# A change to a kernel

A Trainium2 kernel in Tile for eight cores. Each change is traced through the code before it is run; then its result is given, and at the end why.

## The inputs

From the reference program:

~~~python
D_MODEL = 1024
BATCH = 1
SEQ = 1024
DEPTH = 1
PLE_DIM = 256
MIX_WIDTH = D_MODEL
POOL_WIDTH = MIX_WIDTH // 2
POOL_WINDOWS = (2, 4, 8, 16)
N_POOL_GROUPS = len(POOL_WINDOWS)
POOL_GROUP = POOL_WIDTH // N_POOL_GROUPS
HEAD_DIM = 64
ATTN_WIDTH = MIX_WIDTH - POOL_WIDTH
N_Q_HEADS = ATTN_WIDTH // HEAD_DIM
N_KV_HEADS = 2
GQA_GROUP = N_Q_HEADS // N_KV_HEADS
KV_WIDTH = N_KV_HEADS * HEAD_DIM
IN_WIDTH = POOL_WIDTH + ATTN_WIDTH + 2 * KV_WIDTH
WINDOW = 128
BLOCK = 128
D_FF = 4 * D_MODEL
LN_EPS = 1e-5
DEEPNORM_ALPHA = (2 * DEPTH) ** 0.25
DEEPNORM_BETA = (8 * DEPTH) ** -0.25
NEG_INF = -1e30
kernel_name = "hymba_pool_swa_deepnorm_layer"
_drawn_inputs = setup_float32
def setup_float32(seed: int = 0) -> dict:
    key = jax.random.key(0)
    ks = jax.random.split(key, 16)
    f32 = jnp.float32
    def nrm(k, shape, std):
        return jax.random.normal(k, shape, f32) * std
    return {
        "x": nrm(ks[0], (BATCH, SEQ, D_MODEL), 1.0),
        "p": nrm(ks[1], (DEPTH, BATCH, SEQ, PLE_DIM), 1.0),
        "w_in": nrm(ks[2], (DEPTH, D_MODEL, IN_WIDTH), D_MODEL ** -0.5),
        "w_pool": nrm(ks[3], (DEPTH, N_POOL_GROUPS, POOL_GROUP, POOL_GROUP), POOL_GROUP ** -0.5),
        "pool_scale": 1.0 + nrm(ks[4], (DEPTH, POOL_WIDTH), 0.1),
        "attn_sinks": nrm(ks[5], (DEPTH, N_Q_HEADS), 0.5),
        "w_out": nrm(ks[6], (DEPTH, MIX_WIDTH, D_MODEL), MIX_WIDTH ** -0.5 * DEEPNORM_BETA),
        "ln1_g": 1.0 + nrm(ks[7], (DEPTH, D_MODEL), 0.05),
        "ln1_b": nrm(ks[8], (DEPTH, D_MODEL), 0.02),
        "w_ff1": nrm(ks[9], (DEPTH, D_MODEL, D_FF), D_MODEL ** -0.5),
        "w_ff2": nrm(ks[10], (DEPTH, D_FF, D_MODEL), D_FF ** -0.5 * DEEPNORM_BETA),
        "ln2_g": 1.0 + nrm(ks[11], (DEPTH, D_MODEL), 0.05),
        "ln2_b": nrm(ks[12], (DEPTH, D_MODEL), 0.02),
        "w_ple": nrm(ks[13], (DEPTH, PLE_DIM, D_MODEL), PLE_DIM ** -0.5),
        "w_ple_gate": nrm(ks[14], (DEPTH, D_MODEL, D_MODEL), D_MODEL ** -0.5),
        "b_ple_gate": nrm(ks[15], (DEPTH, D_MODEL), 0.02),
    }
def setup_float32(seed=0):
    import zlib
    import numpy as np
    out = dict(_drawn_inputs(seed))
    spreads = {}
    factors = {'attn_sinks': 8.0, 'ln1_b': 3.163, 'ln2_b': 3.22, 'b_ple_gate': 8.0}
    for name, (base, spread) in spreads.items():
        noise = np.random.default_rng([zlib.crc32(name.encode()), seed]).standard_normal(out[name].shape)
        drawn = base * np.exp(spread * noise) if base else spread * noise
        out[name] = __import__('jax').numpy.asarray(drawn.astype(out[name].dtype))
    for name, factor in factors.items():
        out[name] = (out[name] * factor).astype(out[name].dtype)
    return out
def setup_inputs():
    return {k: jnp.asarray(v).astype(jnp.bfloat16) for k, v in setup_float32(0).items()}
~~~

## The kernel

This version passes the check below.

~~~python
import contextlib
import ml_dtypes
import numpy as np
import concourse.bass as bass
from concourse import mybir
from concourse.libnrt import (
    PhysicalAddress,
    get_dma_mask_from_physical,
    logical_to_physical_core_id,
)
BF = mybir.dt.bfloat16
F32 = mybir.dt.float32
ALU = mybir.AluOpType
ACTF = mybir.ActivationFunctionType
AX = mybir.AxisListType
ENG = mybir.EngineType
ALPHA = 2.0 ** 0.25
EPS = 1e-5
WINDOWS = (2, 4, 8, 16)
CHUNKS = (4, 4)
SPLIT = ((0, 80), (80, 48))
BIG = 1.0e32
def input_shard_spec():
    return {
        "p": (None, None, ("core_a", "core_b", "hbm"), None),
        "w_ff1": (None, None, "hbm"),
        "w_ff2": (None, "hbm", None),
    }
def _tables():
    q = np.arange(128)[:, None]
    k = np.arange(256)[None, :]
    dist = (q + 128 - k).astype(np.float64)
    ok = (dist >= 0) & (dist < 128)
    t1 = np.zeros((8, 128, 256), np.float64)
    rec = np.zeros((8, 66), np.float32)
    for r in range(8):
        pos = r * 128 - 128 + k
        t1[r] = np.where(ok & (pos >= 0), dist, BIG)
        t = r * 128 + np.arange(16)
        for g, w in enumerate(WINDOWS):
            rec[r, 16 * g : 16 * g + 16] = 1.0 / np.minimum(t + 1, w)
        rec[r, 64] = float(r > 0)
    t1 = t1.astype(ml_dtypes.bfloat16).view(np.uint16)
    rec = np.ascontiguousarray(np.broadcast_to(rec[:, None, :], (8, 128, 66))).view(np.uint16)
    return np.concatenate([t1, rec], axis=2).view(ml_dtypes.bfloat16)
def kernel(tc, ins, outs):
    nc = tc.nc
    out = outs[0]
    x = ins["x"][0]
    groups = [list(range(8))]
    t1_d = nc.inline_tensor(_tables(), name="band_tab")
    with (
        tc.tile_pool(name="w", bufs=1) as wp,
        tc.tile_pool(name="a", bufs=1) as ap_,
        tc.tile_pool(name="ps", bufs=8, space=bass.MemoryType.PSUM) as pp,
        contextlib.ExitStack() as fstack,
        tc.manual_schedule(engines={ENG.PE, ENG.Activation, ENG.DVE, ENG.SP, ENG.Pool}),
    ):
        fp_ = fstack.enter_context(tc.tile_pool(name="f", bufs=1))
        def fb(shape, dt, name):
            return fp_.tile(shape, dt, name=name)
        def sb(shape, dt, name):
            return ap_.tile(shape, dt, name=name)
        def bank(shape=(128, 512), dt=F32, name="bk"):
            return pp.tile(list(shape), dt, name=name, tag="bk")
        nc.scalar.preload_act_table_set("natural_log_exp_and_others")
        zz = sb([128, 512], BF, "zz")
        nc.vector.memset(zz[:], 0.0)
        ident = sb([128, 128], BF, "ident")
        nc.gpsimd.memset(ident[:], 0.0)
        nc.gpsimd.affine_select(
            out=ident[:], in_=ident[:], pattern=[[-1, 128]], compare_op=ALU.not_equal, fill=1.0, base=0,
            channel_multiplier=1,
        )
        gat = [sb([n, 7, 1024], BF, f"gat{i}") for i, (_, n) in enumerate(SPLIT)]
        sink16 = sb([128, 8], BF, "sink16")
        nc.gpsimd.dma_start(sink16[:], ins["attn_sinks"][0].partition_broadcast(128))
        vrow = fb([44, 128], BF, "vrow")
        for i, n in enumerate(["ln1_g", "ln1_b", "ln2_g", "ln2_b"]):
            nc.gpsimd.dma_start(vrow[8 * i : 8 * i + 8, :], ins[n][0].rearrange("(k p) -> k p", p=128))
        nc.gpsimd.dma_start(vrow[32:36, :], ins["pool_scale"][0].rearrange("(k p) -> k p", p=128))
        brow = sb([80, 1024], BF, "brow")
        prow = sb([128, 256], BF, "prow")
        nc.gpsimd.dma_start(prow[:], ins["p"][0, 0])
        kTp = fb([128, 2, 2, 256], BF, "kTp")
        nc.gpsimd.memset(kTp[:], 0.0)
        ones = sb([128, 128], BF, "ones")
        nc.gpsimd.memset(ones[:], 1.0 / 1024.0)
        epst = sb([128, 1], F32, "epst")
        nc.gpsimd.memset(epst[:], EPS)
        hP = sb([128, 8, 128], BF, "hP")
        crow = sb([16, 8, 128], BF, "crow")
        prc = [sb([128, 8, n], BF, f"prc{i}") for i, (_, n) in enumerate(SPLIT)]
        cstack = contextlib.ExitStack()
        cc = cstack.enter_context(
            tc.collective(
                replica_groups=groups, shared_outs=[hP[:], prc[0][:], prc[1][:], gat[0][:], gat[1][:]], sems=5 + sum(CHUNKS)
            )
        )
        def pair_send(dst, src, sem, after=None):
            for arm in tc.SwitchCoreId([ENG.Pool], n=128):
                me = int(arm) % 128
                peer = PhysicalAddress.from_phys(me ^ 1)
                cc.remote_dma(
                    dst, src, remote_sem=sem, pid=peer.pnc, routing_id=peer.rid,
                    dma_engine_mask=get_dma_mask_from_physical(me, me ^ 1),
                )
            if after is not None:
                after()
            cc.wait_inc(sem, 16, acquire=[dst])
        wsrc = ins["w_in"][0].rearrange("(k p) n -> p k n", p=128)
        wkv = fb([128, 8, 256], BF, "wkv")
        nc.sync.dma_start(wkv[:], wsrc[:, :, 1024:1280])
        sp_pid = nc.partition_id(engines=[ENG.SP, ENG.Activation])
        nc.scalar.dma_start(vrow[36:44, :], ins["b_ple_gate"][0].rearrange("(k p) -> k p", p=128))
        xo = fb([128, 1024], BF, "xo")
        xh = fb([128, 1024], BF, "xh")
        nc.sync.dma_start(xo[:], x[bass.ds(sp_pid * 128, 128), :])
        nc.sync.dma_start(xh[:], x[bass.ds(((sp_pid + 7) % 8) * 128, 128), :])
        wq = [fb([128, 8, 256], BF, f"wq{jj}") for jj in range(2)]
        nc.sync.dma_start(wq[0][:], wsrc[:, :, 512:768])
        tab = fb([128, 388], BF, "tab")
        nc.sync.dma_start(tab[:], t1_d[bass.ds(sp_pid, 1), :, :].squeeze(0))
        dmt = tab[:, 0:256]
        recs = tab[:, 256:384].bitcast(F32).rearrange("p (g t) -> p g t", g=4)
        flag = tab[:, 384:386].bitcast(F32)
        nc.sync.dma_start(wq[1][:], wsrc[:, :, 768:1024])
        wu = fb([128, 8, 512], BF, "wu")
        nc.sync.dma_start(wu[:], wsrc[:, :, 0:512])
        wpool = wp.tile([128, 4, 128], BF, name="wpool")
        nc.sync.dma_start(wpool[:], ins["w_pool"][0].rearrange("g c d -> c g d"))
        wos = ins["w_out"][0]
        wo = [wp.tile([128, 4, 1024], BF, name=f"wo{i}") for i in range(2)]
        for i in (1, 0):
            nc.sync.dma_start(wo[i][:], wos[512 * i : 512 * i + 512, :].rearrange("(k p) n -> p k n", p=128))
        wpl = wp.tile([128, 2, 1024], BF, name="wpl")
        nc.sync.dma_start(wpl[:], ins["w_ple"][0].rearrange("(k p) n -> p k n", p=128))
        wgv = ins["w_ple_gate"][0].rearrange("(k p) n -> p k n", p=128)
        w1s = ins["w_ff1"][0].rearrange("(k p) n -> p k n", p=128)
        w1 = [[wp.tile([128, 2, 1024], BF, name=f"w1_{h}_{i}") for i in range(4)] for h in range(2)]
        def w1_load(h, i):
            nc.sync.dma_start(w1[h][i][:], w1s[:, 2 * i : 2 * i + 2, 1024 * h : 1024 * h + 1024])
        for h, i in ((0, 0), (0, 1), (0, 2), (0, 3), (1, 0)):
            w1_load(h, i)
        for k in range(2):
            nc.sync.dma_start(w1[1][1][:, k : k + 1, :], w1s[:, 2 + k : 3 + k, 1024:2048])
        w2s = ins["w_ff2"][0].rearrange("(k p) n -> p k n", p=128)
        w2 = [wp.tile([128, 16, 256], BF, name=f"w2_{i}") for i in range(4)]
        wg = wp.tile([128, 8, 1024], BF, name="wg")
        def warm(n, wk=None):
            wk = wk or bank(name="wk")
            for _ in range(n):
                nc.tensor.matmul(wk[:], zz[:, 0:128], zz[:], start=True, stop=True)
        warm(9)
        sid = fb([128, 8, 128], BF, "sid")
        for h in range(8):
            nc.vector.tensor_scalar_mul(sid[:, h, :], ident[:], -(2.0 ** -(h + 1)))
        xT = sb([128, 8, 256], BF, "xT")
        vt = fb([128, 2, 128], BF, "vt")
        def xpose(half, src):
            ts = slice(128 * half, 128 * half + 128)
            for c in range(2):
                tp = bank((128, 4, 128), BF, "tp")
                for k in range(4):
                    kk = 4 * c + k
                    nc.tensor.transpose(tp[:, k, :], src[:, 128 * kk : 128 * kk + 128], ident[:])
                if c:
                    nc.scalar.activation(xT[:, 4:8, ts], tp[:], ACTF.Copy)
                else:
                    nc.vector.tensor_copy(xT[:, 0:4, ts], tp[:])
        def vproj(h):
            for k in range(8):
                nc.tensor.matmul(
                    bkv[:, h, :], xT[:, k, 128 * h : 128 * h + 128], wkv[:, k, 128:256],
                    start=(k == 0), stop=(k == 7),
                )
        def kproj(h):
            ts = slice(128 * h, 128 * h + 128)
            bkk = bank((128, 128), F32, "bkk")
            for k in range(8):
                nc.tensor.matmul(bkk[:], wkv[:, k, 0:128], xT[:, k, ts], start=(k == 0), stop=(k == 7))
            return bkk
        def kcopy(h, bkk):
            ts = slice(128 * h, 128 * h + 128)
            for kv in range(2):
                for a in range(2):
                    src = bkk[64 * kv : 64 * kv + 64, :]
                    dst = kTp[64 * a : 64 * a + 64, kv, a, ts]
                    if h:
                        nc.scalar.activation(dst, src, ACTF.Copy)
                    else:
                        nc.vector.tensor_copy(dst, src)
        sk = sb([128, 4, 2], F32, "sk")
        nc.vector.tensor_copy(sk[:], sink16[:].rearrange("p (j g) -> p j g", g=2))
        nsk = sb([128, 4, 2], F32, "nsk")
        nc.vector.tensor_scalar_mul(nsk[:], sk[:], -1.0)
        nm = sb([128, 4, 2], F32, "nm")
        P = [fb([128, 2, 2, 256], BF, f"P{jj}") for jj in range(2)]
        den = sb([128, 4, 2], F32, "den")
        snk = sb([128, 4, 2], F32, "snk")
        rinv = sb([128, 4, 2], F32, "rinv")
        PT = [fb([128, 2, 2, 2, 128], BF, f"PT{jj}") for jj in range(2)]
        qT = [fb([128, 2, 128], BF, f"qT{jj}") for jj in range(2)]
        mixA = [sb([128, 2, 128], BF, f"mixA{jj}") for jj in range(2)]
        mixP = [sb([128, 2, 128], BF, f"mixP{jj}") for jj in range(2)]
        wgf = wg[:].rearrange("p k n -> p (k n)").bitcast(F32)
        us, *ws = [wgf[:, 576 * i : 576 * i + 576].rearrange("p (g t) -> p g t", g=4) for i in range(5)]
        dS = wgf[:, 2880:3392].rearrange("p (g t) -> p g t", g=4)
        vT = sb([128, 44], F32, "vT")
        dT = fb([128, 4, 128], BF, "dT")
        scs = []
        def qproj(jj):
            bkq = bank((128, 2, 128), F32, "bkq")
            for a in range(2):
                j = 2 * jj + a
                for k in range(8):
                    nc.tensor.matmul(
                        bkq[:, a, :], wq[jj][:, k, 128 * a : 128 * a + 128], xT[:, k, 128:256],
                        start=(k == 0), stop=(k == 7),
                    )
            return bkq
        def qcopy(jj, bkq):
            nc.scalar.activation(qT[jj][:], bkq[:], ACTF.Copy, scale=0.125)
        def sbias(jj):
            for j in (2 * jj, 2 * jj + 1):
                sc = bank((128, 2, 256), F32, "sc")
                for g in range(2):
                    nc.tensor.matmul(
                        sc[:, g, :], sid[:, 2 * j + g, :], dmt, start=(g == 0), stop=False, skip_group_check=True
                    )
                scs.append(sc)
        def scores(jj):
            for a in range(2):
                nc.tensor.matmul(
                    scs[2 * jj + a][:], qT[jj][:, a, :], kTp[:, jj], start=False, stop=True, skip_group_check=True
                )
        def smax_max(j):
            nc.vector.tensor_reduce(nm[:, j, :], scs[j][:], axis=AX.X, op=ALU.max, negate=True)
            nc.vector.tensor_tensor(nm[:, j, :], nm[:, j, :], nsk[:, j, :], op=ALU.min)
        def smax_exp(j, gs=(0, 1)):
            for g in gs:
                nc.scalar.activation(
                    P[j // 2][:, j % 2, g, :], scs[j][:, g, :], ACTF.Exp, bias=nm[:, j, g : g + 1],
                    accum_out=den[:, j, g : g + 1],
                )
        def smax_sink(jj):
            js = slice(2 * jj, 2 * jj + 2)
            nc.vector.tensor_add(snk[:, js, :], sk[:, js, :], nm[:, js, :])
            nc.scalar.activation(snk[:, js, :], snk[:, js, :], ACTF.Exp)
        def smax_den(js):
            nc.vector.tensor_add(den[:, js, :], den[:, js, :], snk[:, js, :])
        def smax_rinv(js):
            nc.vector.reciprocal(rinv[:, js, :], den[:, js, :])
        def smax_scale(j, gs=(0, 1)):
            for g in gs:
                nc.vector.tensor_scalar_mul(P[j // 2][:, j % 2, g, :], P[j // 2][:, j % 2, g, :], rinv[:, j, g : g + 1])
        def ptrans(jj, engs):
            for h in range(2):
                tp = bank((128, 2, 2, 128), BF, "tpP")
                for a in range(2):
                    for g in range(2):
                        nc.tensor.transpose(tp[:, g, a, :], P[jj][:, a, g, 128 * h : 128 * h + 128], ident[:])
                if engs[h]:
                    nc.scalar.activation(PT[jj][:, h], tp[:], ACTF.Copy)
                else:
                    nc.vector.tensor_copy(PT[jj][:, h], tp[:])
        def attv(jj):
            av = bank((128, 2, 128), F32, "av")
            for h in range(2):
                for g in range(2):
                    nc.tensor.matmul(
                        av[64 * g : 64 * g + 64], vt[:, h, 64 * jj : 64 * jj + 64], PT[jj][:, h, g],
                        start=(h == 0), stop=(h == 1), skip_group_check=True,
                    )
            nc.scalar.activation(mixA[jj][:], av[:], ACTF.Copy)
        def uproj(c):
            bu = bank((128, 2, 144), F32, "bu")
            for g in range(2):
                gg = 2 * c + g
                for k in range(8):
                    nc.tensor.matmul(
                        bu[:, g, :], wu[:, k, 128 * gg : 128 * gg + 128], xT[:, k, 112:256],
                        start=(k == 0), stop=(k == 7),
                    )
            return bu
        def ucopy(c, bu):
            gs = slice(2 * c, 2 * c + 2)
            nc.scalar.activation(us[:, gs, 0:16], bu[:, :, 0:16], ACTF.Copy, scale=flag)
            nc.scalar.activation(us[:, gs, 16:144], bu[:, :, 16:144], ACTF.Copy)
        def wsum(c, eng):
            src = us
            for i in range(4):
                lo = max(2 * c, i)
                if lo >= 2 * c + 2:
                    break
                n, f = 1 << i, 2 << i
                gs = slice(lo, 2 * c + 2)
                eng.tensor_tensor(
                    ws[i][:, gs, f:144], src[:, gs, f:144], src[:, gs, f - n : 144 - n], op=ALU.add
                )
                src = ws[i]
        def pooled(c):
            for g in (2 * c, 2 * c + 1):
                nc.vector.scalar_tensor_tensor(
                    dT[:, g, 16:128], ws[g][:, g, 32:144], 1.0 / WINDOWS[g], us[:, g, 32:144],
                    op0=ALU.mult, op1=ALU.subtract,
                )
                nc.vector.tensor_mul(dS[:, g, 0:16], ws[g][:, g, 16:32], recs[:, g, :])
            gs = slice(2 * c, 2 * c + 2)
            nc.vector.tensor_sub(dT[:, gs, 0:16], dS[:, gs, 0:16], us[:, gs, 16:32])
        def ymix(c):
            yps = [bank((128, 128), F32, "yp") for _ in range(2)]
            for g in range(2):
                nc.tensor.matmul(yps[g][:], wpool[:, 2 * c + g, :], dT[:, 2 * c + g, :], start=True, stop=True)
            for g in range(2):
                sc_ap = vT[:, 32 + 2 * c + g : 33 + 2 * c + g]
                if c and g:
                    nc.vector.tensor_scalar_mul(mixP[c][:, g, :], yps[g][:], sc_ap)
                else:
                    nc.scalar.activation(mixP[c][:, g, :], yps[g][:], ACTF.Copy, scale=sc_ap)
        xpose(1, xo)
        xpose(0, xh)
        bk1 = kproj(1)
        kcopy(1, bk1)
        bk0 = kproj(0)
        kcopy(0, bk0)
        bq0 = qproj(0)
        qcopy(0, bq0)
        sbias(0)
        scores(0)
        smax_max(0)
        smax_exp(0, (0,))
        bq1 = qproj(1)
        qcopy(1, bq1)
        smax_exp(0, (1,))
        smax_max(1)
        smax_exp(1)
        smax_sink(0)
        sbias(1)
        tpv = bank((128, 44), BF, "tpv")
        nc.tensor.transpose(tpv[:], vrow[:], ident[0:44, 0:44])
        scores(1)
        bkv = bank((128, 2, 128), F32, "bkv")
        vproj(1)
        vproj(0)
        nc.vector.tensor_copy(vT[:], tpv[:])
        smax_max(2)
        smax_exp(2)
        smax_max(3)
        smax_sink(1)
        smax_exp(3)
        smax_den(slice(0, 2))
        smax_rinv(slice(0, 2))
        smax_scale(0)
        smax_den(slice(2, 3))
        smax_scale(1, (0,))
        smax_rinv(slice(2, 3))
        smax_scale(1, (1,))
        smax_den(slice(3, 4))
        smax_scale(2, (0,))
        smax_rinv(slice(3, 4))
        smax_scale(2, (1,))
        bu1 = uproj(1)
        ucopy(1, bu1)
        wsum(1, nc.gpsimd)
        smax_scale(3)
        nc.scalar.activation(vt[:], bkv[:], ACTF.Copy)
        bu0 = uproj(0)
        ucopy(0, bu0)
        ptrans(0, (0, 1))
        ptrans(1, (0, 0))
        wsum(0, nc.vector)
        pooled(0)
        attv(0)
        attv(1)
        pooled(1)
        gx = sb([128, 8, 82], BF, "gx")
        def ln_banks(n):
            return [bank((128, n), F32, "st") for _ in range(2)]
        def ln_stats(st, rs, i, ks):
            for k in ks:
                nc.tensor.matmul(st[i][:], ones[:], rs[:, k, i, :], start=(k == 0), stop=(k == 7))
        def ln_m2(st, n, tag):
            m2 = sb([128, n], F32, "m2" + tag)
            nc.scalar.activation(m2[:], st[0][:], ACTF.Square)
            return m2
        def ln_mu(st, n, tag):
            mus = [sb([16, n], BF, f"mus{i}" + tag) for i in range(2)]
            nc.vector.tensor_scalar_mul(mus[0][:], st[0][0:16, :], e01[:, 0:1])
            return mus
        def ln_var(st, m2, n, tag):
            V = sb([128, n], F32, "V" + tag)
            nc.vector.tensor_sub(V[:], st[1][:], m2[:])
            return V
        def ln_rstd(V, n, tag):
            A = sb([128, n], F32, "A" + tag)
            L = sb([128, n], F32, "L" + tag)
            nc.scalar.activation(L[:], V[:], ACTF.Ln, bias=epst[:])
            nc.scalar.activation(A[:], L[:], ACTF.Exp, scale=-0.5)
            return A
        def ln_sub(st, n, rs, t, ks):
            nc.vector.tensor_sub(
                t[:, ks, :], rs[:, ks, 0, :], st[0][:].unsqueeze(1).broadcast_to([128, ks.stop - ks.start, n])
            )
        rs1 = sb([128, 8, 2, 128], BF, "rs1")
        yos = [bank((128, 2, 128), F32, "yo") for _ in range(5)]
        yob = [(d // 2, d % 2) for d in range(7)] + [(4, 0)]
        def yo_mm(d, ks):
            for i in ks:
                src, w = (mixA, wo[1]) if i < 4 else (mixP, wo[0])
                nc.tensor.matmul(
                    yos[yob[d][0]][:, yob[d][1], :], w[:, i % 4, 128 * d : 128 * d + 128], src[(i % 4) // 2][:, i % 2, :],
                    start=(i == 0 and yob[d][1] == 0), stop=(i == 7), skip_group_check=True,
                )
        for i in (0, 2):
            for d in range(8):
                yo_mm(d, (i, i + 1))
            ymix(i // 2)
        for d in range(6):
            yo_mm(d, (4, 5))
        for ds in ((0, 1), (2, 3), (4, 5), (6,), (7,)):
            for d in ds:
                yo_mm(d, (6, 7) if d < 6 else (4, 5, 6, 7))
            yo = yos[yob[ds[0]][0]]
            s = slice(ds[0], ds[-1] + 1)
            nc.vector.scalar_tensor_tensor(
                rs1[:, s, 0, :], xT[:, s, 128:256], ALPHA, yo[:, 0 : len(ds), :], op0=ALU.mult, op1=ALU.add
            )
            nc.scalar.activation(rs1[:, s, 1, :], rs1[:, s, 0, :], ACTF.Square)
        fstack.close()
        lp_ = fstack.enter_context(tc.tile_pool(name="l", bufs=1, reuse_waits="tile"))
        h1 = sb([128, 8, 128], BF, "h1")
        tb1 = sb([128, 8, 128], BF, "tb1")
        st1 = ln_banks(128)
        for i, ks in ((0, range(6)), (1, range(2)), (0, range(6, 8)), (1, range(2, 8))):
            ln_stats(st1, rs1, i, ks)
        m21 = ln_m2(st1, 128, "1")
        pT = sb([128, 2, 128], BF, "pT")
        tpp = bank((128, 2, 128), BF, "tpp")
        for k in range(2):
            nc.tensor.transpose(tpp[:, k, :], prow[:, 128 * k : 128 * k + 128], ident[:])
        nc.scalar.activation(pT[:], tpp[:], ACTF.Copy)
        V1 = ln_var(st1, m21, 128, "1")
        for i in range(2):
            nc.gpsimd.tensor_copy(gx[:, :, 80 + i], vT[:, 16 + 8 * i : 24 + 8 * i])
        ple = lp_.tile([128, 8, 128], BF, name="ple")
        bps = []
        for c in range(2):
            bp = bank((128, 4, 128), F32, "bp")
            for d in range(4):
                for k in range(2):
                    nc.tensor.matmul(
                        bp[:, d, :], wpl[:, k, 512 * c + 128 * d : 512 * c + 128 * d + 128], pT[:, k, :],
                        start=(k == 0), stop=(k == 1),
                    )
            bps.append(bp)
        ln_sub(st1, 128, rs1, tb1, slice(0, 4))
        A1 = ln_rstd(V1, 128, "1")
        ln_sub(st1, 128, rs1, tb1, slice(4, 6))
        def h1_mul(k):
            nc.vector.tensor_mul(tb1[:, k, :], tb1[:, k, :], A1[:])
        def h1_aff(k):
            if k in (2, 4, 6):
                nc.scalar.activation(
                    h1[:, k, :], tb1[:, k, :], ACTF.Identity, scale=vT[:, k : k + 1], bias=vT[:, 8 + k : 9 + k]
                )
            else:
                nc.vector.tensor_scalar(
                    h1[:, k, :], tb1[:, k, :], vT[:, k : k + 1], vT[:, 8 + k : 9 + k], op0=ALU.mult, op1=ALU.add
                )
        h1_mul(0)
        h1_aff(0)
        h1_mul(1)
        for k in range(2, 8):
            h1_mul(k)
            h1_aff(k - 1)
            if k == 3:
                ln_sub(st1, 128, rs1, tb1, slice(6, 8))
        h1_aff(7)
        for c in range(2):
            nc.scalar.activation(ple[:, 4 * c : 4 * c + 4, :], bps[c][:], ACTF.Copy)
        pair_send(hP[:], h1[:], cc.sems[0], lambda: nc.gpsimd.memset(w1[1][2][:, 0, 0:1], 0.0))
        e01 = sb([16, 2], F32, "e01")
        for i in range(2):
            nc.vector.tensor_reduce(
                e01[:, i : i + 1], ident[0:16, 8 * i : 8 * i + 8], axis=AX.X, op=ALU.add, negate=(i == 0)
            )
        m16 = sb([16, 8], BF, "m16")
        nc.vector.tensor_add(m16[:], ident[0:16, 0:8], ident[0:16, 8:16])
        gdi = sb([128, 8, 128], BF, "gdi")
        for k in range(8):
            nc.vector.tensor_scalar_mul(gdi[:, k, :], ident[:], vT[:, 16 + k : 17 + k])
        for i in (2, 3):
            w1_load(1, i)
        for i in range(4):
            nc.sync.dma_start(w2[i][:], w2s[:, :, 256 * i : 256 * i + 256])
        nc.sync.dma_start(brow[:], ins["ln2_b"][0].partition_broadcast(80))
        nc.sync.dma_start(wg[:, 0:4, :], wgv[:, 0:4, :])
        if True:
            def ff1_banks():
                return [bank((128, 4, 128), F32, "f1") for _ in range(2)]
            def ff1_mm(bks, src, h, k, f):
                nc.tensor.matmul(
                    bks[f // 4][:, f % 4, :], w1[h][k // 2][:, k % 2, 128 * f : 128 * f + 128], src[:, k, :],
                    start=(k == 0 and f % 4 == 0), stop=(k == 7), skip_group_check=True,
                )
            def ff1_evac(bks, HT, r, h, b):
                s = slice(8 * h + 4 * b, 8 * h + 4 * b + 4)
                nc.scalar.activation(r[:, s, :], bks[b][:], ACTF.Relu)
                nc.vector.tensor_mul(HT[:, s, :], r[:, s, :], r[:, s, :])
            def ff1_partner(h):
                bks = ff1_banks()
                for b in range(2):
                    for f in range(4 * b, 4 * b + 4):
                        for k in range(8):
                            ff1_mm(bks, hP, h, k, f)
                    ff1_evac(bks, Hp, rp, h, b)
            Ho = lp_.tile([128, 16, 128], BF, name="Ho")
            Hp = lp_.tile([128, 16, 128], BF, name="Hp")
            ro_, rp = [lp_.tile([128, 16, 128], BF, name=f"rl{i}") for i in range(2)]
            bo0 = ff1_banks()
            for k in range(8):
                for f in range(8):
                    ff1_mm(bo0, h1, 0, k, f)
            for b in range(2):
                ff1_evac(bo0, Ho, ro_, 0, b)
            bo1 = ff1_banks()
            for k in range(4):
                for f in range(8):
                    ff1_mm(bo1, h1, 1, k, f)
            ff1_partner(0)
            for k in range(4, 8):
                for f in range(8):
                    ff1_mm(bo1, h1, 1, k, f)
            for b in range(2):
                ff1_evac(bo1, Ho, ro_, 1, b)
            ff1_partner(1)
            def ff2_banks(X):
                return [bank((128, 4, SPLIT[X][1]), F32, "f2") for _ in range(2)]
            def loc(d, per):
                return (4, 0) if per == 2 and d == 7 else (d // per, d % per)
            def ff2(bks, HT, X, ds, split=16, per=4):
                order = sorted(((d, k) for d in ds for k in range(16)), key=lambda dk: (dk[1] // split, dk))
                for d, k in order:
                    b, o = loc(d, per)
                    nc.tensor.matmul(
                        bks[b][:, o, :], w2[d // 2][:, k, 128 * (d % 2) : 128 * (d % 2) + 128],
                        HT[:, k, SPLIT[X][0] : sum(SPLIT[X])],
                        start=(k == 0 and o == 0), stop=(k == 15), skip_group_check=True,
                    )
            def pair(shape, dt, name):
                return [lp_.tile([n if s == "n" else s for s in shape], dt, name=f"{name}{i}")
                        for i, (_, n) in enumerate(SPLIT)]
            part = pair([128, 8, "n"], BF, "part")
            res = pair(["n", 1024], BF, "res")
            rs2 = pair([128, 8, 2, "n"], BF, "rs2")
            tb2 = pair([128, 8, "n"], BF, "tb2")
            h2 = pair([128, 8, "n"], BF, "h2")
            sg = pair([128, 8, "n"], BF, "sg")
            ga = pair([128, 8, "n"], F32, "ga")
            def send(X):
                after = None if X else lambda: nc.gpsimd.memset(wg[:, 4:8:2, 0:1], 0.0)
                pair_send(prc[X][:], part[X][:], cc.sems[1 + X], after)
                if X == 0:
                    for k in (4, 6):
                        nc.sync.dma_start(wg[:, k : k + 2, :], wgv[:, k : k + 2, :])
            def pevac(X, bks, c):
                s = slice(4 * c, 4 * c + 4)
                nc.vector.scalar_tensor_tensor(
                    part[X][:, s, :], hP[:, s, SPLIT[X][0] : sum(SPLIT[X])], ALPHA, bks[c][:], op0=ALU.mult, op1=ALU.add
                )
            def own(X, bks, b, per=4, n=2):
                d = b * n
                s = slice(d, d + n)
                b, o = loc(d, per)
                nc.vector.tensor_add(rs2[X][:, s, 0, :], prc[X][:, s, :], bks[b][:, o : o + n, :])
                nc.scalar.activation(rs2[X][:, s, 1, :], rs2[X][:, s, 0, :], ACTF.Square)
            rg = lp_.tile([128, 8, 48], BF, name="rg")
            bvb = sb([128, 8], F32, "bvb")
            ccol = sb([128, 2, 8], BF, "ccol")
            c16 = sb([16, 128], BF, "c16")
            def fold(dst, src, k, eng):
                g = vT[:, 16 + k : 17 + k]
                if eng:
                    nc.scalar.activation(dst, src, ACTF.Copy, scale=g)
                else:
                    nc.vector.tensor_scalar_mul(dst, src, g)
            def gcols(bg, c):
                s = slice(4 * c, 4 * c + 4)
                nc.vector.tensor_add(bvb[:, s], bg[c][:, :, 81], vT[:, 36 + 4 * c : 40 + 4 * c])
                nc.vector.tensor_copy(ccol[:, 0, s], bg[c][:, :, 80])
                nc.vector.tensor_copy(ccol[:, 1, s], bvb[:, s])
            def crows():
                cr = bank((16, 128), BF, "cr")
                nc.tensor.transpose(cr[:], ccol[:].rearrange("p i d -> p (i d)"), ident[:])
                nc.vector.tensor_copy(c16[:], cr[:])
                nc.gpsimd.tensor_mul(
                    crow[:], c16[:].unsqueeze(1).broadcast_to([16, 8, 128]), m16[:].unsqueeze(2).broadcast_to([16, 8, 128])
                )
            def gate_banks(n):
                return [bank((128, 4, n), F32, "bg") for _ in range(2)]
            def gate(bg, src, ks, stop):
                for k in ks:
                    for d in range(8):
                        nc.tensor.matmul(
                            bg[d // 4][:, d % 4, :], wg[:, k, 128 * d : 128 * d + 128], src[:, k, :],
                            start=(k == 0 and d % 4 == 0), stop=(stop and k == 7), skip_group_check=True,
                        )
            def gate_bias(X, bg, mus, last):
                for d in range(8):
                    nc.tensor.matmul(
                        bg[d // 4][:, d % 4, :], crow[:, d, :], mus[:],
                        start=False, stop=last, skip_group_check=True,
                    )
            def center(X, st):
                for b in range(2):
                    ln_sub(st, SPLIT[X][1], rs2[X], tb2[X], slice(4 * b, 4 * b + 4))
            def scale(X, A, c):
                s = slice(4 * c, 4 * c + 4)
                (nc.gpsimd if X else nc.vector).tensor_mul(
                    tb2[X][:, s, :], tb2[X][:, s, :], A[:].unsqueeze(1).broadcast_to([128, 4, SPLIT[X][1]])
                )
            def gscale(bg, A, c):
                s = slice(4 * c, 4 * c + 4)
                nc.vector.tensor_mul(ga[0][:, s, :], bg[c][:, :, 0:80], A[:].unsqueeze(1).broadcast_to([128, 4, 80]))
                for d in range(4 * c, 4 * c + 4):
                    nc.scalar.activation(sg[0][:, d, :], ga[0][:, d, :], ACTF.Sigmoid, bias=bvb[:, d : d + 1])
            def gmul(X, c):
                s = slice(4 * c, 4 * c + 4)
                nc.vector.tensor_mul(sg[X][:, s, :], sg[X][:, s, :], ple[:, s, SPLIT[X][0] : sum(SPLIT[X])])
            def gadd(X, c):
                s = slice(4 * c, 4 * c + 4)
                nc.vector.tensor_add(sg[X][:, s, :], sg[X][:, s, :], h2[X][:, s, :])
            def gexp(X, bg, A, s):
                c, n = s.start // 4, s.stop - s.start
                o = slice(s.start % 4, s.start % 4 + n)
                nc.vector.tensor_mul(
                    ga[X][:, s, :], bg[c][:, o, :], A[:].unsqueeze(1).broadcast_to([128, n, SPLIT[X][1]])
                )
                nc.scalar.activation(sg[X][:, s, :], ga[X][:, s, :], ACTF.Sigmoid)
            def gsig(X, s):
                nc.vector.tensor_mul(sg[X][:, s, :], sg[X][:, s, :], ple[:, s, SPLIT[X][0] : sum(SPLIT[X])])
            def rows(X, c):
                ro = bank((SPLIT[X][1], 512), BF, "ro")
                for d in range(4):
                    nc.tensor.transpose(ro[:, 128 * d : 128 * d + 128], sg[X][:, 4 * c + d, :], ident[:])
                cs = slice(512 * c, 512 * c + 512)
                nc.vector.tensor_add(res[X][:, cs], ro[:], brow[:, cs])
            def fevac(X, q, ro):
                cs = slice(256 * q, 256 * q + 256)
                nc.vector.tensor_add(res[X][:, cs], ro[:], brow[0:48, cs])
            def frow(X, q, ro, src, rhs, last):
                for d in range(2):
                    nc.tensor.matmul(
                        ro[:, 128 * d : 128 * d + 128], src[X][:, 2 * q + d, :], rhs(2 * q + d),
                        start=(not last and d == 0), stop=last, skip_group_check=True,
                    )
            def gather(X):
                cols = [slice(w * c, w * c + w) for w in [1024 // CHUNKS[X]] for c in range(CHUNKS[X])]
                sems = [cc.sems[5 + CHUNKS[0] * X + c] for c in range(CHUNKS[X])]
                done = cc.sems[3 + X]
                for arm in tc.SwitchCoreId([ENG.Pool], n=256):
                    me = int(arm) % 128
                    lg = arm.logical
                    r = lg % 8
                    tgt = logical_to_physical_core_id(lg - r, arm.node_id_4, trn_type="TRN2")
                    if r:
                        dst = PhysicalAddress.from_phys(tgt)
                        assert dst.rid == arm.pa.rid
                        mask = get_dma_mask_from_physical(me, tgt)
                        eng = [e for e in range(16) if mask >> e & 1][:8]
                        for cs, sem in zip(cols, sems):
                            cc.remote_dma(
                                gat[X][:, r - 1, cs], res[X][:, cs], remote_sem=sem, local_sem=done, pid=dst.pnc,
                                routing_id=dst.rid, dma_engine_mask=sum(1 << e for e in eng),
                            )
                        cc.wait_inc(done, 8 * len(cols), acquire_for_writing=[res[X][:]])
                    else:
                        for cs, sem in zip(cols, sems):
                            cc.wait_inc(sem, 56, acquire=[gat[X][:, :, cs]])
            def store(X):
                w = 1024 // CHUNKS[X]
                p0, n = SPLIT[X]
                with tc.If(sp_pid == 0):
                    (nc.scalar if X else nc.sync).dma_start(out[0, p0 : p0 + n, :], res[X][:])
                    for c in range(CHUNKS[X]):
                        cs = slice(w * c, w * c + w)
                        nc.sync.dma_start(
                            out[0, 128:1024, :].rearrange("(r p) n -> p r n", p=128)[p0 : p0 + n, :, cs],
                            gat[X][:, :, cs],
                        )
            b0 = ff2_banks(0)
            ff2(b0, Hp, 0, range(0, 4), split=12)
            pevac(0, b0, 0)
            ff2(b0, Hp, 0, range(4, 6))
            b1 = ff2_banks(0)
            ff2(b1, Ho, 0, range(0, 2))
            ff2(b0, Hp, 0, range(6, 8))
            pevac(0, b0, 1)
            send(0)
            ff2(b1, Ho, 0, range(2, 8))
            for b in range(4):
                own(0, b1, b)
            b2 = ff2_banks(1)
            ff2(b2, Hp, 1, range(0, 2))
            stA = ln_banks(80)
            for i in range(2):
                ln_stats(stA, rs2[0], i, range(8))
            m2A = ln_m2(stA, 80, "20")
            VA = ln_var(stA, m2A, 80, "20")
            ff2(b2, Hp, 1, range(2, 8))
            AA = ln_rstd(VA, 80, "20")
            ln_sub(stA, 80, rs2[0], tb2[0], slice(0, 4))
            ln_sub(stA, 80, rs2[0], tb2[0], slice(4, 8))
            for k in range(8):
                if k == 3:
                    pevac(1, b2, 0)
                fold(gx[:, k, 0:80], tb2[0][:, k, :], k, k in (2, 4, 6))
            pevac(1, b2, 1)
            nc.scalar.preload_act_table_set("sigmoid_and_others")
            send(1)
            for c in range(2):
                s = slice(4 * c, 4 * c + 4)
                nc.vector.tensor_mul(h2[0][:, s, :], gx[:, s, 0:80], AA[:].unsqueeze(1).broadcast_to([128, 4, 80]))
            bgA = gate_banks(82)
            gate(bgA, gx, range(8), True)
            for c in range(2):
                gcols(bgA, c)
                gscale(bgA, AA, c)
            b3 = [bank((128, 2, SPLIT[1][1]), F32, "f2") for _ in range(5)]
            ff2(b3, Ho, 1, range(0, 2), per=2)
            crows()
            ff2(b3, Ho, 1, range(2, 6), per=2)
            own(1, b3, 0, 2)
            for k in range(2):
                fold(rg[:, k, :], rs2[1][:, k, 0, :], k, 0)
            for c in range(2):
                gmul(0, c)
                gadd(0, c)
            nc.scalar.preload_act_table_set("natural_log_exp_and_others")
            for b in (1, 2):
                own(1, b3, b, 2)
            for k in range(2, 6):
                fold(rg[:, k, :], rs2[1][:, k, 0, :], k, 0)
            for d in (6, 7):
                ff2(b3, Ho, 1, (d,), per=2)
                own(1, b3, d, 2, 1)
            for k in range(6, 8):
                fold(rg[:, k, :], rs2[1][:, k, 0, :], k, 1)
            for c in range(2):
                rows(0, c)
            gather(0)
            store(0)
            bgB = gate_banks(48)
            stB = ln_banks(48)
            for i in range(2):
                ln_stats(stB, rs2[1], i, range(8))
            gate(bgB, rg, range(8), False)
            m2B = ln_m2(stB, 48, "21")
            VB = ln_var(stB, m2B, 48, "21")
            VsB = sb([16, 48], F32, "VsB")
            nc.vector.tensor_scalar(VsB[:], VB[0:16, :], EPS, e01[:, 1:2], op0=ALU.add, op1=ALU.mult)
            musB = ln_mu(stB, 48, "21")
            ln_sub(stB, 48, rs2[1], tb2[1], slice(0, 4))
            AB = ln_rstd(VB, 48, "21")
            nc.vector.tensor_mul(musB[1][:], VsB[:], AB[0:16, :])
            nc.vector.tensor_add(musB[1][:], musB[1][:], musB[0][:])
            ln_sub(stB, 48, rs2[1], tb2[1], slice(4, 8))
            nc.scalar.preload_act_table_set("sigmoid_and_others")
            gate_bias(1, bgB, musB[1], True)
            ros = [bank((48, 256), F32, "ro") for _ in range(4)]
            pcs = (slice(0, 2), slice(2, 4), slice(4, 8))
            for c in range(2):
                scale(1, AB, c)
            for p in pcs:
                gexp(1, bgB, AB, p)
            for p in pcs[:2]:
                gsig(1, p)
            for q in range(4):
                frow(1, q, ros[q], tb2, lambda d: gdi[:, d, :], False)
            for q in range(4):
                if q == 1:
                    gsig(1, pcs[2])
                frow(1, q, ros[q], sg, lambda d: ident[:], True)
                fevac(1, q, ros[q])
            gather(1)
            store(1)
            cstack.close()
~~~

## The check

Each version is built for the chip and then run in the instruction-level simulator with its race detector on. The run must end, and the outputs must be finite and agree with the reference within bounds. A version can fail by a data race, a semaphore race, a deadlock, NaN or inf, wrong values, a read of memory that it has not written, or a refusal by the build. The simulator fills memory that was never written with NaN and refuses most reads of bytes that still belong to an earlier tile. Tile gives a tile its slot at its first write; tiles of one tag take their slots in the order in which the code first writes them, while other ready work may be reordered; a deadlock over slots is found when the kernel is built.

## Change 1, to the kernel above

~~~diff
--- before.py
+++ after.py
@@ -729,8 +729,9 @@
                 gscale(bgA, AA, c)
             b3 = [bank((128, 2, SPLIT[1][1]), F32, "f2") for _ in range(5)]
             ff2(b3, Ho, 1, range(0, 2), per=2)
+            ff2(b3, Ho, 1, range(2, 4), per=2)
             crows()
-            ff2(b3, Ho, 1, range(2, 6), per=2)
+            ff2(b3, Ho, 1, range(4, 6), per=2)
             own(1, b3, 0, 2)
             for k in range(2):
                 fold(rg[:, k, :], rs2[1][:, k, 0, :], k, 0)
@@ -740,23 +741,23 @@
             nc.scalar.preload_act_table_set("natural_log_exp_and_others")
             for b in (1, 2):
                 own(1, b3, b, 2)
-            for k in range(2, 6):
-                fold(rg[:, k, :], rs2[1][:, k, 0, :], k, 0)
             for d in (6, 7):
                 ff2(b3, Ho, 1, (d,), per=2)
                 own(1, b3, d, 2, 1)
-            for k in range(6, 8):
-                fold(rg[:, k, :], rs2[1][:, k, 0, :], k, 1)
             for c in range(2):
                 rows(0, c)
+            for k in range(2, 6):
+                fold(rg[:, k, :], rs2[1][:, k, 0, :], k, 0)
             gather(0)
             store(0)
             bgB = gate_banks(48)
             stB = ln_banks(48)
             for i in range(2):
                 ln_stats(stB, rs2[1], i, range(8))
+            m2B = ln_m2(stB, 48, "21")
+            for k in range(6, 8):
+                fold(rg[:, k, :], rs2[1][:, k, 0, :], k, 1)
             gate(bgB, rg, range(8), False)
-            m2B = ln_m2(stB, 48, "21")
             VB = ln_var(stB, m2B, 48, "21")
             VsB = sb([16, 48], F32, "VsB")
             nc.vector.tensor_scalar(VsB[:], VB[0:16, :], EPS, e01[:, 1:2], op0=ALU.add, op1=ALU.mult)
~~~

### Trace

1. Hunks in order.
 - Hunk 1: `ff2(b3, Ho, 1, range(2, 6), per=2)` is cut into `range(2, 4)` before `crows()` and `range(4, 6)` after it. It touches `b3[1]`, `b3[2]`, `cr` and the tag "bk".
 - Hunk 2a: the DVE folds of `rg[:, 2..5]` move behind `rows(0, c)`. They touch `rg`, `rs2[1]` and the `ro` banks.
 - Hunk 2b: the ACT folds of `rg[:, 6..7]` move from before `rows` to after `ln_stats`.
 - Hunk 2c: `ln_m2(stB, 48, "21")` moves ahead of those folds and of `gate`. It touches `stB[0]` and `m2B`.

2. Does the split change any matmul flag? With `per=2`, `loc` gives d=2 (1,0), d=3 (1,1), d=4 (2,0), d=5 (2,1). The sort key has `dk[1] // 16 == 0` throughout, so order is d, then k = 0..15. d=2,k=0 has start; d=3,k=0 has no start, finds bits cleared by d=2's start, and overwrites its own columns 48..95. The last, d=5,k=15, has stop. The old single call ran 2,3,4,5 in the same order, so every flag is identical.

3. Can the transpose into `cr`, now between d=3 and d=4, disturb an open sum? The Trainium skill's PSUM page says a 2-byte transpose clears the bits of its bank. `cr` is its own `bank(...)` tile padded to a whole bank, so only that bank is hit. `b3[0]` and `b3[1]` are finished by then, and `b3[2]` has not started.

4. Does the new first-write order run the eight slots dry? Numbering first writes from `b0[0]`: b0 0,1; b1 2,3; `b2[0]` 4; stA 5,6; `b2[1]` 7; bgA 8,9; `b3[0]` 10. Formerly `cr` was 11 and `b3[1]` 12; now `b3[1]` is 11 and `cr` 12. Then `b3[2..4]` 13..15, ro 16,17, stB 18,19, bgB 20,21.
 - Counting eight back as a safe bound, it is enough that `b1[1]` is freed by `own(0, b1, 3)` before `b3[1]`, and `b2[0]` by `pevac(1, b2, 0)` before `cr`. Both stand earlier in the code.
 - By the same count it is enough that bgA is freed by `gcols` and `gscale` before ro 16,17, that `own(1, b3, 0, 2)` and `own(1, b3, 1, 2)` have run before stB 18,19, and the `c16` copy and `own(1, b3, 2, 2)` before bgB 20,21. All precede their new users. The longest-lived set before `crows` ends is bgA, `b3[0]`, `b3[1]`, `cr`: five of eight.

5. Is `cr` fed in time? `ccol` is written by `gcols(bgA, 0)` and `gcols(bgA, 1)` on DVE, ahead of the ff2 calls. The 32 extra matmuls on PE before the transpose need only `w2`, `Ho` and a slot, none of which comes from `crows`. `crow` is first read in `gate_bias`, much later.

6. Are the delayed DVE folds written before `gate` reads them? k=0,1 stay after `own(1, b3, 0, 2)`. k=2..5 read `rs2[1][:, k, 0, :]` from `own` b=1,2, done before the d loop. The folds come after `rows(0, 1)` and before `gate(bgB, rg, range(8), False)`. `rows` needs `sg[0]`, `ident`, `brow`, and no `rg`, and it stands ahead of these folds in the code, so it cannot wait on them.

7. Does ACT now wait in a circle? ACT order: `own` squares, Square of `stB[0]`, fold 6, fold 7. The Square needs the eight `ln_stats` matmuls for i=0, which need `rs2[1]` and `ones`. PE runs both statistics before `gate`, so nothing in `ln_stats` waits on `rg[:, 6:8]`. `gate` at k=6 waits for the fold; the fold waits for nothing behind `gate`. `rs2[1][:, 6:8]` comes from `own(1, b3, 6, 2, 1)` and `own(1, b3, 7, 2, 1)`, earlier. `ln_var` still reads `m2B` after its write.

8. Does ACT read `stB[0]` while PE writes it? `stB[1]` is a separate bank and `gate` writes bgB banks, so the Square overlaps only other banks. Copy with a `[128, 1]` scale and Square were both in use under `natural_log_exp_and_others`, whose preload still stands ahead, and the sigmoid preload still follows `ln_rstd`.

9. Do the moves past `gather(0)` and `store(0)` tie cores together? `gather(0)` waits on Pool for remote pieces whose senders need only `res[0]`, written by `rows(0)` before it. On each sender nothing moved stands in front of `rows(0)` except removed work. The ACT folds now follow the `tc.If`, whose X=0 body issues on SP only, reading `res[0]` and `gat[0]`; neither is an input to those folds nor written by them.

10. Weighing: no fault found. The riskiest new access is `gate` reading `rg[:, 6:8]` from the later ACT folds; it is closed by the folds standing before `gate(bgB, rg, range(8), False)` and depending only on statistics PE issues earlier. Arithmetic is unchanged. The forecast is a pass.

Verdict before the run: it passes the check (chance of passing: 94 in 100).

### Result

The version passed the check.

## Why change 1 passed

A near version read memory that it had not written, or went out of bounds:

~~~text
concourse.bass_interp.WorkerFailure: Worker process crashed during simulation: 5 (exit code 1), 6 (exit code 1)
Worker 5 raised RuntimeError: Attempt to read data for sbuf tensor rg_1100 (id: 96) accessed memory that's potentially conflicting with
- dT_229 (line 61, id: 65)
(The other workers' errors are in this exception's `raised`, and on stderr.)
~~~

From that version to this one:

~~~diff
--- before.py
+++ after.py
@@ -755,8 +755,8 @@
             for i in range(2):
                 ln_stats(stB, rs2[1], i, range(8))
-            gate(bgB, rg, range(8), False)
             m2B = ln_m2(stB, 48, "21")
             for k in range(6, 8):
                 fold(rg[:, k, :], rs2[1][:, k, 0, :], k, 1)
+            gate(bgB, rg, range(8), False)
             VB = ln_var(stB, m2B, 48, "21")
             VsB = sb([16, 48], F32, "VsB")
~~~

The place most easily broken is `gate(bgB, rg, range(8), False)`, which reads `rg[:, k, :]` for k = 0 to 7. The last two columns, `rg[:, 6:8]`, are now written only by `fold(rg[:, k, :], rs2[1][:, k, 0, :], k, 1)` on ACT, moved behind `ln_stats` and `m2B`. What keeps this right is program position: the `for k in range(6, 8)` loop stands before the `gate` call, so the reads at k = 6 and 7 come after recorded writes and wait for them.

The near version differs only in that `gate` stood before that loop. At trace time its matmuls then had no writer of `rg[:, 6:8]` to depend on. `rg` comes from `lp_`, the pool opened after `fstack.close()` released the "f" pool that held `dT`, so the unwritten columns still carried the earlier tile's data. The message says so: a read of `rg_1100` conflicting with `dT_229`, raised by worker 5; worker 6 crashed too, but its error is not printed. It names the tile, not the columns; that columns 6 and 7 are meant follows from the diff. The rule comes from the check's statement and the message: most reads of bytes still belonging to an earlier tile are refused, the read by `gate` among them.

On a chip. No chip run of this version is shown, and a pass in the simulator leaves that open.

The trace in hindsight. Step 10 decided it, naming the `rg[:, 6:8]` read and the folds before `gate`; step 7 showed ACT and PE do not wait in a circle.

Step 9 is false where it says that `gather(0)` waits on Pool. By default `cc.wait_inc` only declares the count that a semaphore will gain and holds no engine; among what waits are this core's later accesses to the buffers named in `acquire`, such as the store's reads of `gat[0]`. The conclusion stands, since no moved line touches `gat[0]` or `res[0]`.

Two smaller slips change nothing. Step 1 says that the DVE folds touch the `ro` banks, but they read `rs2[1]` and `vT` and write `rg`; it is `rows` that touches `ro` there. Step 10 says that the ACT folds depend only on statistics, but their data come from `rs2[1]` and `vT`, and the statistics hold them only through the Square ahead of them on ACT.

Step 4's "five of eight" is an upper count for the moment of the `cr` transpose, because bgA is freed as far as `gcols` and `gscale` have run. Its count by eight, which settles slots, holds as a safe bound. The pass settles the slot and ACT-order doubts for this check.

To carry over. When a change moves the writes of part of a tile past other work, check that every written slice still stands in the code before the first call that reads the whole tile, above all where the tile reuses a closed pool's space.
